# Row-paired index and window logits on TensorE, reordered q-split work on GpSimd, and attention-head evacuation moved one step earlier

A Trainium2 kernel in raw Bass, reviewed for correctness before it was run.

## The reference

~~~python
import math
import jax, jax.numpy as jnp
from jax import lax
import numpy as np
D_MODEL = 1024
BATCH = 1
SEQ = 512
DEPTH = 2
N_MIXERS = 2
N_HEADS = 16
A_LATENT = 128
A_VHEAD = 64
IDX_HEADS = 8
IDX_DIM = 64
TOPK_MAX = 256
Q_BLOCK = 128
B_KV_HEADS = 2
B_HEAD_DIM = 64
WINDOW = 128
D_FF = ((8 * D_MODEL + 3 * 256 - 1) // (3 * 256)) * 256
REL_BUCKETS = 32
REL_MAX_DIST = 128
EPS = 1e-6
A_SIZES = [N_HEADS * A_LATENT, A_LATENT, IDX_HEADS * IDX_DIM, IDX_DIM, IDX_HEADS]
A_IN = sum(A_SIZES)
B_SIZES = [N_HEADS * B_HEAD_DIM, B_KV_HEADS * B_HEAD_DIM, B_KV_HEADS * B_HEAD_DIM]
B_IN = sum(B_SIZES)
N_A_LAYERS = (DEPTH + 1) // 2
N_B_LAYERS = DEPTH // 2
kernel_name = "hybrid_dsa_swa_sink_t5bias_swiglu"
def _split(proj, sizes):
    offs, o = [], 0
    for s in sizes[:-1]:
        o += s
        offs.append(o)
    return jnp.split(proj, offs, axis=-1)
def rms_norm(x, g):
    xf = x.astype(jnp.float32)
    y = xf * lax.rsqrt(jnp.mean(xf * xf, axis=-1, keepdims=True) + EPS)
    return (y * g.astype(jnp.float32)).astype(x.dtype)
def rel_bucket(rel):
    n = jnp.maximum(rel, 0)
    max_exact = REL_BUCKETS // 2
    nf = jnp.maximum(n, max_exact).astype(jnp.float32)
    large = max_exact + (jnp.log(nf / max_exact) / math.log(REL_MAX_DIST / max_exact)
                         * (REL_BUCKETS - max_exact)).astype(jnp.int32)
    large = jnp.minimum(large, REL_BUCKETS - 1)
    return jnp.where(n < max_exact, n, large)
def dsa_mixer(h, w_in, latent_g, w_uv, w_out, rel_bias):
    B, T, _ = h.shape
    H, R = N_HEADS, A_LATENT
    k_sel = min(TOPK_MAX, T // 4)
    nblk = T // Q_BLOCK
    q_lat, c_kv, q_idx, k_idx, w_idx = _split(h @ w_in, A_SIZES)
    q_lat = q_lat.reshape(B, T, H, R)
    q_idx = q_idx.reshape(B, T, IDX_HEADS, IDX_DIM)
    c_kv = rms_norm(c_kv, latent_g)
    w_idx = w_idx * (IDX_HEADS ** -0.5)
    def to_blocks(a):
        return jnp.moveaxis(a.reshape((B, nblk, Q_BLOCK) + a.shape[2:]), 1, 0)
    s_pos = jnp.arange(T)
    def block(args):
        i, qlb, qib, wib = args
        t_pos = i * Q_BLOCK + jnp.arange(Q_BLOCK)
        dots = jnp.einsum('bqjd,bsd->bqjs', qib, k_idx) * (IDX_DIM ** -0.5)
        score = jnp.einsum('bqj,bqjs->bqs', wib, jax.nn.relu(dots)).astype(jnp.float32)
        causal = s_pos[None, :] <= t_pos[:, None]
        score = jnp.where(causal[None], score, -jnp.inf)
        _, idx = lax.top_k(score, k_sel)
        valid = idx <= t_pos[None, :, None]
        kv = jax.vmap(lambda c, ix: c[ix])(c_kv, idx)
        logits = jnp.einsum('bqhr,bqkr->bhqk', qlb, kv).astype(jnp.float32) * (R ** -0.5)
        bias = rel_bias[rel_bucket(t_pos[None, :, None] - idx)]
        logits = logits + jnp.transpose(bias, (0, 3, 1, 2)).astype(jnp.float32)
        logits = jnp.where(valid[:, None], logits, -jnp.inf)
        p = jax.nn.softmax(logits, axis=-1).astype(kv.dtype)
        return jnp.einsum('bhqk,bqkr->bqhr', p, kv)
    o = lax.map(block, (jnp.arange(nblk), to_blocks(q_lat), to_blocks(q_idx), to_blocks(w_idx)))
    o = jnp.moveaxis(o, 0, 1).reshape(B, T, H, R)
    o = jnp.einsum('bthr,hrd->bthd', o, w_uv).reshape(B, T, H * A_VHEAD)
    return o @ w_out
def swa_mixer(h, w_in, b_in, sinks, w_out, b_out, rel_bias):
    B, T, _ = h.shape
    W, G, KV, Dh = WINDOW, N_HEADS // B_KV_HEADS, B_KV_HEADS, B_HEAD_DIM
    nb = T // W
    q, k, v = _split(h @ w_in + b_in, B_SIZES)
    q = q.reshape(B, nb, W, KV, G, Dh)
    k = k.reshape(B, nb, W, KV, Dh)
    v = v.reshape(B, nb, W, KV, Dh)
    def with_prev(a):
        prev = jnp.pad(a, ((0, 0), (1, 0), (0, 0), (0, 0), (0, 0)))[:, :-1]
        return jnp.concatenate([prev, a], axis=2)
    kk, vv = with_prev(k), with_prev(v)
    logits = jnp.einsum('bnqkgd,bnskd->bnkgqs', q, kk).astype(jnp.float32) * (Dh ** -0.5)
    rel = (W + jnp.arange(W))[:, None] - jnp.arange(2 * W)[None, :]
    in_win = (rel >= 0) & (rel < W)
    key_exists = (jnp.arange(nb)[:, None] * W + jnp.arange(2 * W)[None, :] - W) >= 0
    mask = in_win[None] & key_exists[:, None, :]
    bias = rel_bias[rel_bucket(rel)].reshape(W, 2 * W, KV, G)
    logits = logits + jnp.transpose(bias, (2, 3, 0, 1)).astype(jnp.float32)
    logits = jnp.where(mask[None, :, None, None], logits, -jnp.inf)
    sink = jnp.broadcast_to(sinks.reshape(KV, G)[None, None, :, :, None, None].astype(jnp.float32),
                            logits.shape[:-1] + (1,))
    p = jax.nn.softmax(jnp.concatenate([logits, sink], axis=-1), axis=-1)[..., :-1]
    o = jnp.einsum('bnkgqs,bnskd->bnqkgd', p.astype(vv.dtype), vv)
    return o.reshape(B, T, N_HEADS * Dh) @ w_out + b_out
def swiglu(h, w_gate_up, w_down):
    g, u = jnp.split(h @ w_gate_up, 2, axis=-1)
    return (jax.nn.silu(g) * u) @ w_down
def setup_inputs(seed: int = 0) -> dict:
    key = jax.random.key(seed)
    ks = jax.random.split(key, 20)
    f = jnp.float32
    def w(k, shape, fan_in):
        return jax.random.normal(k, shape, f) * (fan_in ** -0.5)
    def gain(k, shape):
        return 1.0 + 0.02 * jax.random.normal(k, shape, f)
    return {
        "x": jax.random.normal(ks[0], (BATCH, SEQ, D_MODEL), f),
        "rel_bias": 0.5 * jax.random.normal(ks[1], (REL_BUCKETS, N_HEADS), f),
        "attn_norm": gain(ks[2], (DEPTH, D_MODEL)),
        "ffn_norm": gain(ks[3], (DEPTH, D_MODEL)),
        "final_norm": gain(ks[4], (D_MODEL,)),
        "a_w_in": w(ks[5], (N_A_LAYERS, D_MODEL, A_IN), D_MODEL),
        "a_latent_norm": gain(ks[6], (N_A_LAYERS, A_LATENT)),
        "a_w_uv": w(ks[7], (N_A_LAYERS, N_HEADS, A_LATENT, A_VHEAD), A_LATENT),
        "a_w_out": w(ks[8], (N_A_LAYERS, N_HEADS * A_VHEAD, D_MODEL), N_HEADS * A_VHEAD),
        "b_w_in": w(ks[9], (N_B_LAYERS, D_MODEL, B_IN), D_MODEL),
        "b_b_in": 0.02 * jax.random.normal(ks[10], (N_B_LAYERS, B_IN), f),
        "b_sinks": 0.5 * jax.random.normal(ks[11], (N_B_LAYERS, N_HEADS), f),
        "b_w_out": w(ks[12], (N_B_LAYERS, N_HEADS * B_HEAD_DIM, D_MODEL), N_HEADS * B_HEAD_DIM),
        "b_b_out": 0.02 * jax.random.normal(ks[13], (N_B_LAYERS, D_MODEL), f),
        "ffn_w_gate_up": w(ks[14], (DEPTH, D_MODEL, 2 * D_FF), D_MODEL),
        "ffn_w_down": w(ks[15], (DEPTH, D_FF, D_MODEL), D_FF),
    }
def reference(x, rel_bias, attn_norm, ffn_norm, final_norm,
              a_w_in, a_latent_norm, a_w_uv, a_w_out,
              b_w_in, b_b_in, b_sinks, b_w_out, b_b_out,
              ffn_w_gate_up, ffn_w_down):
    for layer in range(DEPTH):
        j = layer // N_MIXERS
        h = rms_norm(x, attn_norm[layer])
        if layer % N_MIXERS == 0:
            x = x + dsa_mixer(h, a_w_in[j], a_latent_norm[j], a_w_uv[j], a_w_out[j], rel_bias)
        else:
            x = x + swa_mixer(h, b_w_in[j], b_b_in[j], b_sinks[j], b_w_out[j], b_b_out[j], rel_bias)
        h = rms_norm(x, ffn_norm[layer])
        x = x + swiglu(h, ffn_w_gate_up[layer], ffn_w_down[layer])
    return rms_norm(x, final_norm)
_drawn_inputs = setup_inputs
def setup_inputs(seed=0):
    import zlib
    import numpy as np
    out = dict(_drawn_inputs(seed))
    spreads = {}
    factors = {'ffn_norm': 2.842,
     'final_norm': 8.289,
     'a_latent_norm': 6.796,
     'b_b_in': 21.914,
     'b_sinks': 31.51,
     'b_b_out': 18.451}
    for name, (base, spread) in spreads.items():
        noise = np.random.default_rng([zlib.crc32(name.encode()), seed]).standard_normal(out[name].shape)
        drawn = base * np.exp(spread * noise) if base else spread * noise
        out[name] = __import__('jax').numpy.asarray(drawn.astype(out[name].dtype))
    for name, factor in factors.items():
        out[name] = (out[name] * factor).astype(out[name].dtype)
    return out
~~~

## The kernel before

This version passed the check below.

Parts that the change does not touch are left out, as marked.

~~~python
from contextlib import ExitStack
import numpy as np
import concourse.bass as bass
from concourse import mybir
F32 = mybir.dt.float32
F32R = mybir.dt.float32r
ALU = mybir.AluOpType
ACT = mybir.ActivationFunctionType
P = 128
D = 1024
T = 512
DM = D // P
NB = T // P
FF = 2816
FT = FF // P
H = 16
R = 128
DH = 64
JI = 8
TOPK = 128
BUCKETS, MAX_DIST = 32, 128
EPS = 1e-6
BIG = 1e30
TAKEN = -3e38
A_CKV, A_QI, A_KI = H * R, H * R + R, H * R + R + JI * DH
OFF = [0, P, 3 * P, 6 * P]
CAUSAL = 10 * P
OFFB = [0, P, 3 * P, 5 * P]
WIN = 7 * P
C_ID, C_DUP, C_CAUSAL, C_WIN, C_HOT = 0, P, 2 * P, 3 * P, 5 * P
GLEN = 640
C_END = C_HOT + GLEN
# ... lines 33 to 36 left out
SLOT = 2048
KD = FT // 2
CUT_WIDE, CUT_DOWN = (1024, 2048), (768, KD * P)
# ... lines 40 to 50 left out
Q_OF_STEP = {0: 3, 1: 4, 3: 5, 4: 6, 5: 7}
# ... lines 52 to 69 left out
def trunk(nc, x_in, rel_bias, par_in, a_w_in, a_w_uv, a_w_out, b_w_in, b_sinks, b_w_out,
          w_gate_up, w_down, consts, bias_row, bias_toep, out):
    ctx = ExitStack()
    with ctx:
        def sb(name, shape, dt=F32, where=ctx):
            return where.enter_context(nc.sbuf_tensor(name, shape, dt))
        def sem(name):
            return ctx.enter_context(nc.semaphore(name))
# ... lines 78 to 181 left out
        ps = ctx.enter_context(nc.psum_tensor("ps", [P, 8, T], F32))
# ... lines 183 to 186 left out
        G_ATTN, G_FFN, G_FINAL, B_IN, B_OUT, G_LAT = (0, 8), (16, 24), 32, 40, 50, 58
        GAIN = [G_ATTN[0], G_FFN[0], G_ATTN[1], G_FFN[1]]
# ... lines 189 to 241 left out
        TAB = 16
# ... lines 243 to 253 left out
        def _(sp):
            def slab(n, it, src):
                for dst, s in src(n % 2):
                    if n >= 2:
                        sp.wait_ge(lo_done, 2 * (n - 1) + 4 * it)
                    sp.dma_start(dst, s).then_inc(raw_full[n % 2], 16)
            def wide(w, c0):
                def src(slot):
# ... lines 262 to 292 left out
            aw = a_w_in[0].rearrange("(k p) n -> p k n", p=P)
            sp.dma_start(r0[:, :, 0:DH + JI], aw[:, :, A_KI:A_KI + DH + JI]).then_inc(raw_full[0], 16)
            sp.dma_start(r0[:, :, P:2 * P], aw[:, :, A_CKV:A_CKV + R]).then_inc(raw_full[0], 16)
            slab(1, 0, wide(a_w_in[0], A_QI))
# ... lines 297 to 333 left out
            def bo_slab(n):
                v = raw[:, n % 2, :].rearrange("p (k n) -> p k n", k=DM)
                c0 = (n - S_BO) * 256
                for a in range(2):
                    sp.wait_ge(lo_done, 2 * (n - 1))
                    sp.dma_start(v[a * DH:(a + 1) * DH, :, :],
                                 b_w_out[0, a * 512:(a + 1) * 512, c0:c0 + 256]
                                 .rearrange("(k p) n -> p k n", p=DH)).then_inc(raw_full[n % 2], 16)
            pair_in(0)
            pair_in(1)
# ... lines 344 to 359 left out
        def _(pool):
            def split_lo_half(n, half, it=0):
                pool.wait_ge(hi_done, 2 * n + half + 1 + 4 * it)
                nc.gpsimd.tensor_tensor(pieces(w_lo, n)[half], pieces(raw, n)[half],
                                        pieces(w_hi, n)[half].bitcast(F32), ALU.subtract)\
                    .then_inc(lo_done, 1)
            def split_lo(n, it=0):
                for half in range(2):
                    split_lo_half(n, half, it)
            nc.gpsimd.memset(ones[:, :], 1.0).then_inc(set_up, 1)
            nc.gpsimd.memset(eps[:, :], EPS).then_inc(set_up, 1)
            nc.gpsimd.memset(ss[:, :], 0.0).then_inc(set_up, 1)
            nc.gpsimd.memset(raw[:, 0, :].rearrange("p (k n) -> p k n", k=DM)[:, :, DH + JI:P], 0.0)\
                .then_inc(set_up, 1)
            nc.gpsimd.memset(work[:, :], 0.0).then_inc(set_up, 1)
            pool.wait_ge(tab_in, TAB)
            pool.wait_ge(set_up, 5)
            for i in range(1, NB):
                d = OFF[i] - P + i * P
                nc.gpsimd.tensor_tensor(work[:, d:d + P], work[:, d:d + P], causal, ALU.subtract)\
                    .then_inc(acc_zero, 1)
            for n in range(S_A2 + 2):
                split_lo(n)
            def q_part(h):
                if h == 0:
                    pool.wait_ge(row_out, 16)
                pool.wait_ge(qh_done, h + 1)
                nc.gpsimd.tensor_tensor(q_lo[:, h, :], q_new[h % 2], q_hi[:, h, :].bitcast(F32),
                                        ALU.subtract).then_inc(ql_done, 1)
            for i in range(6):
                q_part(2 * i)
                q_part(2 * i + 1)
                split_lo(S_A2 + 2 + i)
                if i == 1:
                    pool.wait_ge(uvh_done, 1)
                    nc.gpsimd.tensor_tensor(uv_lo[:, :, :], uv_raw[:, :, :], uv_hi[:, :, :].bitcast(F32),
                                            ALU.subtract).then_inc(uvl_done, 1)
            for h in range(12, H):
                q_part(h)
            def normalise(h):
                par = h % 2
                pool.wait_ge(rinv_done, h + 1)
                for i in reversed(range(NB)):
                    at = prob[par][:, OFF[i]:OFF[i] + (i + 1) * P]
                    nc.gpsimd.tensor_scalar(at, at, rinv[:, par, i:i + 1], None, ALU.mult).then_inc(nrm_done, 1)
            for k in range(1, H + 1):
                normalise(k - 1)
                if k in (13, 14):
                    split_lo_half(S_AO, k - 13)
            for n in range(S_AO + 1, S_F0 + 2):
                split_lo(n)
            def feed_forward(s_gu, s_d):
                with pool.Fori(0, (FT - 2) // 2) as i:
                    for v in range(2):
                        split_lo(s_gu + 2 + v, i)
                split_lo(s_d)
                split_lo(s_d + 1)
                with pool.Fori(0, (2 * DM - 2) // 2) as i:
                    for v in range(2):
                        split_lo(s_d + 2 + v, i)
            feed_forward(S_F0, S_D0)
            split_lo(S_BK)
            split_lo(S_BK + 1)
            pool.wait_ge(unit_done, U_BK)
            nc.gpsimd.memset(v_hi[:, :, :, :].bitcast(F32), 0.0).then_inc(pad_done, 1)
            nc.gpsimd.memset(v_lo[:, :, :, :].bitcast(F32), 0.0).then_inc(pad_done, 1)
            split_lo(S_BQ + 1)
            for j in range(DM):
                par = j % 2
                pool.wait_ge(bqh_done, j + 1)
                nc.gpsimd.tensor_tensor(bq_lo[:, par, :], bq_raw[:, par, :],
                                        bq_hi[:, par, :].bitcast(F32), ALU.subtract).then_inc(bql_done, 1)
                for a in range(2):
                    if j >= 2:
                        pool.wait_ge(bneg_done, 8 * (j - 1))
                    pool.wait_ge(btoep_full[par], 32 * (j // 2 + 1))
                    nc.gpsimd.tensor_tensor(b_bm[:, par, a, :], b_toep[:, par, a, :], window, ALU.add)\
                        .then_inc(bbias_done, 1)
                if j in (0, 2, 5, 7):
                    split_lo(S_BQ + 2 + j // 2)
            for n in range(S_BO + 2, S_F1 + 2):
                split_lo(n)
            feed_forward(S_F1, S_D1)
        @block.tensor
        def _(pe):
            def mm3(dst, wh, wl, xh, xl, start, stop, **kw):
                nc.tensor.matmul(dst, wh, xh, start=start, stop=False, **kw)
                nc.tensor.matmul(dst, wh, xl, start=False, stop=False, **kw)
                return nc.tensor.matmul(dst, wl, xh, start=False, stop=stop, **kw)
            def tile(dst, n, it, col, ncol, rhs_hi, rhs_lo, k0=0, nk=DM, start=True, stop=True):
                second = 0 if S_BQ <= n < S_BO else (CUT_DOWN if nk == KD else CUT_WIDE)[0] // ncol
                for k in range(nk):
                    if col == 0 and k in (0, second):
                        pe.wait_ge(lo_done, 2 * n + 1 + (k >= second) + 4 * it)
                    c = k * ncol + col
                    last = mm3(dst, w_hi[:, n % 2, c:c + P], w_lo[:, n % 2, c:c + P],
                               rhs_hi(k0 + k), rhs_lo(k0 + k), start and k == 0, stop and k == nk - 1)
                last.then_inc(unit_done, 1)
            def first_tiles(dst, n, e):
                for k in range(DM):
                    if k in (0, CUT_WIDE[0] // 256):
                        pe.wait_ge(lo_done, 2 * n + 1 + (k > 0))
                    pe.wait_ge(xlo_done, DM * e + k + 1)
                    for u in range(2):
                        c = k * 256 + u * P
                        last = mm3(dst[u], w_hi[:, n % 2, c:c + P], w_lo[:, n % 2, c:c + P],
                                   xh(k), xl(k), k == 0, k == DM - 1)
                        if k == DM - 1:
                            last.then_inc(unit_done, 1)
            def xh(k):
                return xs_hi[:, k * T:(k + 1) * T]
            def xl(k):
                return xs_lo[:, k * T:(k + 1) * T]
            def norm_sum(e):
                pe.wait_ge(ss_done, DM * (e + 1))
                nc.tensor.matmul(ps[:, 6, :], ones[:, :], ss[:, :], start=True, stop=True).then_inc(ss_sum, 1)
            pe.wait_ge(tab_in, TAB)
            pe.wait_ge(small_in, 16)
            nc.tensor.transpose(ps[:, 7, 0:59], par_rows[:, :], ident[0:59, 0:59]).then_inc(par_t, 1)
            for m in range(DM):
                if m == 0:
# ... lines 481 to 483 left out
                for t in range(NB):
                    last = nc.tensor.transpose(ps[:, m % 4, t * P:(t + 1) * P],
                                               x_tok[:, t, m * P:(m + 1) * P], ident)
                last.then_inc(x_tr, 1)
            pe.wait_ge(hot_in, 32)
            pe.wait_ge(rel_one, 1)
            nc.tensor.matmul(ps[0:H, 5, :], rel_sb[:, :], hot[:, 0:T], start=True, stop=True).then_inc(g_mm, 1)
            nc.tensor.matmul(ps[0:H, 4, 0:GLEN - T], rel_sb[:, :], hot[:, T:GLEN], start=True, stop=True).then_inc(g_mm, 1)
            pe.wait_ge(x_new, 6)
            first_tiles((ps[:, 0, :], ps[:, 1, :]), 0, 0)
            pe.wait_ge(set_up, 3)
            norm_sum(0)
            tile(ps[:, 2, :], 1, 0, 0, 256, xh, xl)
            tile(ps[:, 3, :], 1, 0, P, 256, xh, xl)
            pe.wait_ge(kw_done, 2)
            nc.tensor.matmul(ps[:, 4, :], dup, kw[0:DH, :], start=True, stop=True).then_inc(ki_dup, 1)
            for i in range(1, NB):
                last = nc.tensor.transpose(ps[:, 7, i * JI:(i + 1) * JI], kw[DH:DH + JI, i * P:(i + 1) * P],
                                           ident[DH:DH + JI, DH:DH + JI])
            last.then_inc(w_tr, 1)
            pe.wait_ge(craw_done, 1)
            tile(ps[:, 0, :], 2, 0, 0, 256, xh, xl)
            tile(ps[:, 1, :], 2, 0, P, 256, xh, xl)
            pe.wait_ge(ki_l, 1)
            for i in range(1, NB):
                h = i - 1
                n = S_A2 + h // 2
                pe.wait_ge(qa_done, h + 1)
                pe.wait_ge(lo_done, 2 * n + 2)
                for j in range(JI):
                    d = h * JI + j
                    if d >= 4:
                        pe.wait_ge(relu_done, d - 3)
                    if d < 4:
                        pe.wait_ge(qi_l, d + 1)
                    r = slice(DH * (j % 2), DH * (j % 2) + DH)
                    mm3(ps[:, (d + 2) % 4, 0:(i + 1) * P], qi_hi[r, j // 2, i * P:(i + 1) * P],
                        qi_lo[r, j // 2, i * P:(i + 1) * P], ki_hi[r, 0:(i + 1) * P],
                        ki_lo[r, 0:(i + 1) * P], True, True).then_inc(dots, 1)
                    c = j * 256 + (h % 2) * P
                    last = mm3(ps[:, 4 + h % 2, :], w_hi[:, n % 2, c:c + P], w_lo[:, n % 2, c:c + P],
                               xh(j), xl(j), j == 0, j == DM - 1)
                last.then_inc(unit_done, 1)
            pe.wait_ge(csq_done, 1)
            nc.tensor.matmul(ps[:, 6, :], ones[:, :], sq[:, 0, :], start=True, stop=True).then_inc(css_sum, 1)
            pe.wait_ge(relu_done, 3 * JI)
            pe.wait_ge(qa_done, 4)
            tile(ps[:, 3, :], S_A2 + 1, 0, P, 256, xh, xl)
            def q_tile(v, i):
                pe.wait_ge(qa_done, 4 * i + v + 3)
                tile(ps[:, v, :], S_A2 + 2 + v // 2, i, (v % 2) * P, 256, xh, xl)
            with pe.Fori(0, 2) as i:
                for v in range(4):
                    q_tile(v, i)
            for v in range(3):
                q_tile(v, 2)
            tile(ps[:, 3, :], S_A2 + 7, 0, P, 256, xh, xl)
            def out_first(s0, hi, lo, done, ks, per=1):
                for k in ks:
                    pe.wait_ge(done, per * (k + 1))
                    pe.wait_ge(lo_done, 2 * s0 + 2)
                    for u in range(2):
                        c = k * 256 + u * P
                        last = mm3(ps[:, u, :], w_hi[:, s0 % 2, c:c + P], w_lo[:, s0 % 2, c:c + P],
                                   hi[:, k, :], lo[:, k, :], k == 0, k == DM - 1)
                        if k == DM - 1:
# ... lines 550 to 556 left out
            def values(j):
# ... lines 558 to 563 left out
                mm3(ps[:, 4 + s, :], cT_hi[:, s * P:(s + 1) * P], cT_lo[:, s * P:(s + 1) * P],
                    uv_hi[:, h0:h0 + 8, :], uv_lo[:, h0:h0 + 8, :], True, True).then_inc(av_mm, 1)
            def logits(k):
                if k == 0:
# ... lines 568 to 674 left out
            def b_project(u):
# ... lines 676 to 678 left out
                for k in range(DM):
                    c = k * 256 + (u % 2) * P
                    last = mm3(ps[:, 4, :], w_hi[:, n % 2, c:c + P], w_lo[:, n % 2, c:c + P],
                               xh(k), xl(k), k == 0, k == DM - 1)
                last.then_inc(unit_done, 1)
            def b_turn(h2, a, k):
                par = k % 2
                for b in range(2):
                    pe.wait_ge(bnrm_done, 4 * (2 * h2 + a) + 3 + b)
                    if k >= 3 or a == 1:
                        pe.wait_ge(bptl_done, 4 * h2 + 2 * a - 1 + b)
                    for s in (2 * b, 2 * b + 1):
                        c0 = (s % 2) * 2 * P
                        own = OFFB[s] + (P if s else 0)
                        last = nc.tensor.transpose(ps[:, 5 + b, c0:c0 + P], b_prob[:, par, a, own:own + P], ident)
                        if s < NB - 1:
                            nxt = OFFB[s + 1]
                            last = nc.tensor.transpose(ps[:, 5 + b, c0 + P:c0 + 2 * P],
                                                       b_prob[:, par, a, nxt:nxt + P], ident)
                    last.then_inc(bpt_done, 1)
            b_project(2)
            pe.wait_ge(bkl_done, 1)
            pe.wait_ge(bqr_done, 2)
            def b_step(k):
                par = k % 2
                if 2 <= k < DM + 2:
                    h2 = k - 2
                    b_turn(h2, 0, k)
                for a in range(2):
                    if k < DM:
                        if a == 0:
                            pe.wait_ge(bql_done, k + 1)
                        r = slice(a * DH, (a + 1) * DH)
                        for b in range(2):
                            if k >= 1:
                                pe.wait_ge(bneg_done, 8 * (k - 1) + 4 * a + 2 * b + 2)
                            for i in (2 * b, 2 * b + 1):
                                n = P if i == 0 else 2 * P
                                c0 = (0, P, 0, 2 * P)[i]
                                k0 = max(i - 1, 0) * P
                                last = mm3(ps[:, 2 * a + b, c0:c0 + n], bq_hi[r, par, i * P:(i + 1) * P],
                                           bq_lo[r, par, i * P:(i + 1) * P], bk_hi[r, k0:k0 + n],
                                           bk_lo[r, k0:k0 + n], True, True)
                            last.then_inc(blg_done, 1)
                if 2 <= k < DM + 2:
                    b_turn(h2, 1, k)
                if k in Q_OF_STEP:
                    b_project(Q_OF_STEP[k])
                if k == DM:
                    pe.wait_ge(bneg_done, 8 * DM)
                if k >= DM:
                    out_first(S_BO, bo_hi, bo_lo, bol_done, range(2 * (k - DM) + 2, 2 * (k - DM) + 4))
                if 2 <= k < DM + 2:
                    for a in range(2):
                        for s in range(NB):
                            if s % 2 == 0:
                                pe.wait_ge(bptl_done, 4 * h2 + 2 * a + s // 2 + 1)
                            if a == 0 and s == 0 and k == 2:
                                pe.wait_ge(vl_done, 2)
                            if a == 0 and s == 0 and k >= 3:
                                pe.wait_ge(bol_done, h2)
                            n = 2 * P if s < NB - 1 else P
                            last = mm3(ps[:, 7, s * P:s * P + n], v_hi[:, a, s, :], v_lo[:, a, s, :],
                                       bpt_hi[:, a, s * 2 * P:s * 2 * P + n], bpt_lo[:, a, s * 2 * P:s * 2 * P + n],
                                       a == 0 and s == 0, a == 1 and s == NB - 1, skip_group_check=True)
                    last.then_inc(bo_done, 1)
            for k in range(DM + 2):
                b_step(k)
                if k == DM - 1:
                    pe.wait_ge(bneg_done, 8 * DM - 4)
                    out_first(S_BO, bo_hi, bo_lo, bol_done, range(0, 2))
            out_first(S_BO, bo_hi, bo_lo, bol_done, range(6, DM))
# ... lines 751 to 753 left out
            for t in range(NB):
                last = nc.tensor.matmul(ps[:, 6, t:t + 1], ss[:, t * P:(t + 1) * P], ones[:, 0:1],
                                        start=True, stop=True)
            last.then_inc(ss_sum, 1)
        @block.scalar
        def _(act):
# ... lines 760 to 762 left out
            def split_half(n, half, it=0, after=0):
                if half == 0:
                    act.wait_ge(raw_full[n % 2], 32 * (n // 2 + 1) + 32 * it)
                    if n >= 2:
                        act.wait_ge(unit_done, after)
                nc.scalar.copy(pieces(w_hi, n)[half], pieces(raw, n)[half]).then_inc(hi_done, 1)
            def split_after(m, it=0):
                split_hi(m + 2, it, units_through(m) + (1 if is_down(m) else 2) * 2 * it)
# ... lines 771 to 811 left out
            act.wait_ge(ki_dup, 1)
            nc.scalar.copy(ki_hi, ps[:, 4, :]).then_inc(ki_h, 1)
            for u in range(2):
                act.wait_ge(unit_done, u + 3)
                nc.scalar.copy(qi_hi[:, u, :], ps[:, 2 + u, :]).then_inc(qi_h, 1)
            split_after(1)
            for u in range(2):
                act.wait_ge(unit_done, u + 5)
                nc.scalar.copy(qi_hi[:, 2 + u, :], ps[:, u, :]).then_inc(qi_h, 1)
            split_after(2)
            def q_head(h):
# ... lines 823 to 827 left out
            for i in range(1, NB):
                for j in range(JI):
                    d = (i - 1) * JI + j
                    act.wait_ge(dots, d + 1)
                    if d >= 4:
                        act.wait_ge(acc_done, d - 3)
                    nc.scalar.activation(relu[:, d % 4, 0:(i + 1) * P], ps[:, (d + 2) % 4, 0:(i + 1) * P],
                                         ACT.Relu).then_inc(relu_done, 1)
                if i == 2:
                    split_after(S_A2)
# ... lines 838 to 845 left out
            act.wait_ge(uv_full, 16)
            act.wait_ge(acc_done, 3 * JI)
            nc.scalar.copy(uv_hi[:, :, :], uv_raw[:, :, :]).then_inc(uvh_done, 1)
            act.wait_ge(tab_in, TAB)
            nc.scalar.copy(ident_r[:, :], ident).then_inc(id_done, 1)
            q_head(2)
            for i in range(5):
                split_after(S_A2 + 1 + i)
                q_head(2 * i + 3)
                q_head(2 * i + 4)
            for h in range(13, H):
                q_head(h)
            def value_hi(j):
                s, h0 = j % 4, 8 * (j // 4)
                act.wait_ge(av_mm, j + 1)
                nc.scalar.copy(v_slot(w_hi, h0, s), ps[:, 4 + s, :]).then_inc(av_h, 1)
            def split_late(n, half, heads):
                act.wait_ge(raw_full[n % 2], 32 * (n // 2 + 1))
                act.wait_ge(o_done, heads)
                nc.scalar.copy(pieces(w_hi, n)[half], pieces(raw, n)[half]).then_inc(hi_done, 1)
            def turned_hi(h):
                par = h % 2
                for t, (b, c0, n) in enumerate(((2, 7 * P, 3 * P), (1, 4 * P, 3 * P), (0, 0, 4 * P))):
                    act.wait_ge(pt_done, 3 * h + t + 1)
                    if h >= 2 and t == 0:
                        act.wait_ge(o_done, h - 1)
                    nc.scalar.copy(pt_hi[:, par, c0:c0 + n], ps[:, 3 + b, 0:n]).then_inc(pth_done, 1)
            def exponents(k):
                par = k % 2
                for i in range(NB):
                    at = prob[par][:, OFF[i]:OFF[i] + (i + 1) * P]
                    act.wait_ge(neg_done, 4 * k + i + 1)
                    nc.scalar.activation(at, at, ACT.Exp, bias=low[:, par, i:i + 1], scale=-1.0,
                                         accum_out=rsum[:, par, i:i + 1]).then_inc(exp_done, 1)
            def heads_hi(h):
                act.wait_ge(o_done, h + 1)
                nc.scalar.copy(oT_hi[own(h), h // 2, :], ps[own(h), 6 + h % 2, :]).then_inc(oTh_done, 1)
            for k in range(H + 3):
                if 2 <= k < H + 2:
                    turned_hi(k - 2)
                if k >= 4:
                    heads_hi(k - 4)
                if k < H:
                    exponents(k)
                if k < 2:
                    for j in range(4 * k, 4 * k + 4):
                        value_hi(j)
                if k in (12, 13):
                    split_late(S_AO, k - 12, 8)
            heads_hi(H - 1)
            for half in range(2):
                split_late(S_AO + 1, half, H)
            def out_proj(s0, e):
                with act.Fori(0, 2) as i:
                    for v in range(2):
                        split_after(s0 + v, i)
                        for u in range(2):
                            new_x(e, 2 * v + u + 4 * i, u, GAIN[e])
            def feed_forward(layer, e, s_gu, s_d):
                norm(e)
                load_table(ACT.Silu)
                def ff_tile(j, it=0):
                    split_after(s_gu + j, it)
                    t = FT * layer + j + 2 * it
                    act.wait_ge(gate_done, t + 1)
                    nc.scalar.activation(silu[:, :], gate[:, :], ACT.Silu).then_inc(silu_done, 1)
                    n0 = held(act, t + 1)
                    act.wait_ge(tab_in, TAB)
# ... lines 914 to 921 left out
                def down_tile(m, it=0):
# ... lines 923 to 925 left out
                    if e + 1 < 4:
                        new_x(e + 1, m + 2 * it, m % 2, GAIN[e + 1])
                    else:
                        last_x(m, it)
                def last_x(m, it):
# ... lines 931 to 968 left out
            act.wait_ge(kvb_done, 1)
            nc.scalar.copy(bk_hi[:, :], kv[:, 0, :]).then_inc(bkh_done, 1)
            act.wait_ge(nqb_done, 1)
            def b_bias(u):
# ... lines 973 to 975 left out
            def b_q(j):
                if j >= 2:
                    act.wait_ge(blg_done, 4 * (j - 1))
                act.wait_ge(bqa_done, j + 1)
                nc.scalar.copy(bq_hi[:, j % 2, :], bq_raw[:, j % 2, :]).then_inc(bqh_done, 1)
            b_bias(0)
            b_q(0)
# ... lines 983 to 992 left out
            def b_step(k):
# ... lines 994 to 1009 left out
                for a in range(2):
                    if k < DM:
                        for i in range(NB):
                            n = P if i == 0 else 2 * P
                            at = b_prob[:, par, a, OFFB[i]:OFFB[i] + n]
                            act.wait_ge(bneg_done, 8 * k + 4 * a + i + 1)
                            nc.scalar.activation(at, at, ACT.Exp, bias=b_low[:, par, a, i:i + 1], scale=-1.0,
                                                 accum_out=b_rsum[:, par, a, i:i + 1])
# ... lines 1018 to 1037 left out
        def _(dve):
            def lo_part(dst, src, hi, done):
                nc.vector.tensor_tensor(dst, src, hi, ALU.subtract).then_inc(done, 1)
            def new_x(e, m, par, gain=None):
                c = DM * e + m
# ... lines 1043 to 1084 left out
            dve.wait_ge(unit_done, 1)
            nc.vector.tensor_tensor(kw[0:DH, :], ps[0:DH, 0, :], rstd[0:DH, :], ALU.mult).then_inc(kw_done, 1)
            nc.vector.tensor_copy(kw[DH:DH + JI, :], ps[DH:DH + JI, 0, :]).then_inc(kw_done, 1)
            dve.wait_ge(unit_done, 2)
            nc.vector.tensor_tensor(c_raw, ps[:, 1, :], rstd[:, :], ALU.mult).then_inc(craw_done, 1)
# ... lines 1090 to 1103 left out
            def topk_round(r):
                for i in range(1, NB):
                    n0 = held(dve, 6 * r + 1)
                    dve.wait_ge(acc_done, 3 * JI)
                    dve.wait_ge(topk, n0)
                    nc.vector.max(top8[:, i - 1, :], work[:, OFF[i] - P:OFF[i] - P + (i + 1) * P])\
                        .then_inc(topk, 1)
                for i in range(1, NB):
                    row = work[:, OFF[i] - P:OFF[i] - P + (i + 1) * P]
                    n0 = held(dve, 6 * r + 1 + i)
                    dve.wait_ge(acc_done, 3 * JI)
                    dve.wait_ge(topk, n0)
                    nc.vector.match_replace(out=row, in_to_replace=top8[:, i - 1, :], in_values=row,
# ... lines 1117 to 1119 left out
            for i in range(1, NB):
                n = (i + 1) * P
                row = work[:, OFF[i] - P:OFF[i] - P + n]
                for j in range(JI):
                    d = (i - 1) * JI + j
                    dve.wait_ge(relu_done, d + 1)
                    if j:
                        dve.wait_ge(acc_done, d)
# ... lines 1128 to 1170 left out
            def value_lo(j):
                s, h0 = j % 4, 8 * (j // 4)
                dve.wait_ge(av_h, j + 1)
                lo_part(v_slot(w_lo, h0, s), ps[:, 4 + s, :], v_slot(w_hi, h0, s).bitcast(F32), av_l)
            def turned_lo(h):
                par = h % 2
                for t, (b, c0, n) in enumerate(((2, 7 * P, 3 * P), (1, 4 * P, 3 * P), (0, 0, 4 * P))):
                    dve.wait_ge(pth_done, 3 * h + t + 1)
                    lo_part(pt_lo[:, par, c0:c0 + n], ps[:, 3 + b, 0:n],
                            pt_hi[:, par, c0:c0 + n].bitcast(F32), ptl_done)
            def heads_lo(h):
                dve.wait_ge(oTh_done, h + 1)
                lo_part(oT_lo[own(h), h // 2, :], ps[own(h), 6 + h % 2, :],
                        oT_hi[own(h), h // 2, :].bitcast(F32), oTl_done)
            def invert(h):
                dve.wait_ge(exp_done, 4 * h + 4)
                nc.vector.reciprocal(rinv[:, h % 2, :], rsum[:, h % 2, :]).then_inc(rinv_done, 1)
            for k in range(H + 3):
                if 1 <= k <= H:
                    invert(k - 1)
                if k >= 4:
                    heads_lo(k - 4)
                if 2 <= k < H + 2:
                    turned_lo(k - 2)
                if k < H:
                    lowest(k)
                if k < 2:
                    for j in range(4 * k, 4 * k + 4):
                        value_lo(j)
            heads_lo(H - 1)
            def out_proj(u0, e, bias):
                with dve.Fori(0, 2) as i:
                    for v in range(4):
                        m = v + 4 * i
                        dve.wait_ge(unit_done, u0 + 1 + m)
                        if bias is None:
                            nc.vector.tensor_tensor(x[:, m, :], ps[:, v, :], x[:, m, :], ALU.add)\
                                .then_inc(x_new, 1)
                        else:
                            nc.vector.scalar_tensor_tensor(x[:, m, :], ps[:, v, :],
                                                           params[:, bass.ds(bias + m, 1)], x[:, m, :],
                                                           ALU.add, ALU.add).then_inc(x_new, 1)
                        new_x(e, m, v % 2, GAIN[e])
            def feed_forward(layer, e, u_gu, u_d):
                norm(e)
                def ff_tile(v, it):
                    t = FT * layer + v + 2 * it
                    b = 2 * v
# ... lines 1219 to 1256 left out
            def b_scale(u):
# ... lines 1258 to 1260 left out
                else:
                    dve.wait_ge(bql_done, u - 1)
                nc.vector.scalar_tensor_tensor(bq_raw[:, u % 2, :], ps[:, 2 + u if u < 2 else 4, :],
                                               -float(DH) ** -0.5, rstd[:, :], ALU.mult, ALU.mult)\
# ... lines 1265 to 1268 left out
            for a in range(2):
                lo_part(v_lo[:, a, :, a * DH:(a + 1) * DH],
                        ps[:, 7, :].rearrange("p (s c) -> p s c", s=NB)[:, :, a * DH:(a + 1) * DH],
                        v_hi[:, a, :, a * DH:(a + 1) * DH].bitcast(F32), vl_done)
            b_scale(2)
            def b_step(k):
# ... lines 1275 to 1280 left out
                        if k >= 2:
                            dve.wait_ge(bsinkp_done, 2 * (k - 1))
                        for two, one in ((sink2, sink), (nsink2, nsink)):
                            nc.vector.tensor_copy(two[:, par, a:a + 1], one[:, bass.ds(j, 1)])\
                                .then_inc(bsink2_done, 1)
                def lo_heads(a):
                    for b, n in enumerate((4 * P, 3 * P)):
                        c0 = b * 4 * P
                        dve.wait_ge(bpth_done, 4 * (k - 2) + 2 * a + b + 1)
                        lo_part(bpt_lo[:, a, c0:c0 + n], ps[:, 5 + b, 0:n],
                                bpt_hi[:, a, c0:c0 + n].bitcast(F32), bptl_done)
                if 2 <= k < DM + 2:
                    lo_heads(0)
                for a in range(2):
                    if k < DM:
                        for i in range(NB):
                            n = P if i == 0 else 2 * P
                            c0 = (0, P, 0, 2 * P)[i]
                            dve.wait_ge(blg_done, 4 * k + 2 * a + i // 2 + 1)
                            dve.wait_ge(bbias_done, 2 * k + a + 1)
                            dve.wait_ge(bsink2_done, 4 * k + 4)
                            if k >= 2:
                                dve.wait_ge(bpt_done, 4 * (k - 2) + 2 * a + 2)
                            nc.vector.tensor_tensor_reduce(
                                out=b_prob[:, par, a, OFFB[i]:OFFB[i] + n], in0=ps[:, 2 * a + i // 2, c0:c0 + n],
                                in1=b_bm[:, par, a, 2 * P - n:2 * P], scale=1.0, scalar=nsink2[:, par, a:a + 1],
                                op0=ALU.add, op1=ALU.min, accum_out=b_low[:, par, a, i:i + 1])\
                                .then_inc(bneg_done, 1)
                if 2 <= k < DM + 2:
                    lo_heads(1)
                for a in range(2):
                    if 1 <= k < DM + 1:
                        p1 = 1 - par
                        dve.wait_ge(bsinkp_done, 2 * k - 1 + a)
                        nc.vector.tensor_tensor(b_rsum[:, p1, a, :], b_rsum[:, p1, a, :], b_sinkp[:, p1, a, :],
                                                ALU.add).then_inc(brs_done, 1)
                        dve.wait_ge(brs_done, 2 * k - 1 + a)
                        nc.vector.reciprocal(b_rinv[:, p1, a, :], b_rsum[:, p1, a, :]).then_inc(brinv_done, 1)
                        for i in range(NB):
                            n = P if i == 0 else 2 * P
                            if i == 0:
                                dve.wait_ge(brinv_done, 2 * k - 1 + a)
# ... lines 1323 to 1341 left out
_INS = ['x', 'rel_bias', 'parameter_rows', 'a_w_in', 'a_w_uv', 'a_w_out', 'b_w_in', 'b_sinks', 'b_w_out',
# ... lines 1343 to 1347 left out
def kernel(**inputs):
# ... lines 1349 to 1354 left out
    for name in _INS:
        a = np.ascontiguousarray(inputs[name])
        arrays[f"in_{name}"] = a
        args.append(nc.dram_tensor(f"in_{name}", a.shape, F32, kind="ExternalInput").ap())
    arrays["in_tables"] = tables()
    args.append(nc.dram_tensor("in_tables", (P, C_END), F32, kind="ExternalInput").ap())
    args.append(nc.dram_tensor("bias_row", (H, GLEN), F32, kind="Internal").ap())
    args.append(nc.dram_tensor("bias_toep", (H, P, T), F32, kind="Internal").ap())
    args.append(nc.dram_tensor("out_x", (1, T, D), F32, kind="ExternalOutput").ap())
# ... lines 1364 to 1367 left out
~~~

## The change

The change interleaves the two 64-row matmul chains of a head pair through `mm3_two`, so that both halves of the PE array can work together in the index dots and in the sliding-window logits. GpSimd now splits each weight slab before the q heads that ScalarE produces after that slab, so TensorE gets its next weights sooner. ScalarE and VectorE evacuate each finished attention head one pipeline step earlier, after that step's exponent or minimum work. Semaphore counts are adapted to paired completion.

~~~diff
--- before.py
+++ after.py
@@ -385,17 +385,20 @@
                     pool.wait_ge(row_out, 16)
                 pool.wait_ge(qh_done, h + 1)
                 nc.gpsimd.tensor_tensor(q_lo[:, h, :], q_new[h % 2], q_hi[:, h, :].bitcast(F32),
                                         ALU.subtract).then_inc(ql_done, 1)
-            for i in range(6):
-                q_part(2 * i)
+            split_lo(S_A2 + 2)
+            for h in range(3):
+                q_part(h)
+            for i in range(1, 6):
+                split_lo(S_A2 + 2 + i)
                 q_part(2 * i + 1)
-                split_lo(S_A2 + 2 + i)
-                if i == 1:
+                q_part(2 * i + 2)
+                if i == 2:
                     pool.wait_ge(uvh_done, 1)
                     nc.gpsimd.tensor_tensor(uv_lo[:, :, :], uv_raw[:, :, :], uv_hi[:, :, :].bitcast(F32),
                                             ALU.subtract).then_inc(uvl_done, 1)
-            for h in range(12, H):
+            for h in range(13, H):
                 q_part(h)
             def normalise(h):
                 par = h % 2
                 pool.wait_ge(rinv_done, h + 1)
@@ -445,8 +448,13 @@
             def mm3(dst, wh, wl, xh, xl, start, stop, **kw):
                 nc.tensor.matmul(dst, wh, xh, start=start, stop=False, **kw)
                 nc.tensor.matmul(dst, wh, xl, start=False, stop=False, **kw)
                 return nc.tensor.matmul(dst, wl, xh, start=False, stop=stop, **kw)
+            def mm3_two(dst, wh, wl, xh, xl):
+                for w, x, first, end in ((wh, xh, True, False), (wh, xl, False, False), (wl, xh, False, True)):
+                    for u in range(2):
+                        last = nc.tensor.matmul(dst[u], w[u], x[u], start=first, stop=end)
+                return last
             def tile(dst, n, it, col, ncol, rhs_hi, rhs_lo, k0=0, nk=DM, start=True, stop=True):
                 second = 0 if S_BQ <= n < S_BO else (CUT_DOWN if nk == KD else CUT_WIDE)[0] // ncol
                 for k in range(nk):
                     if col == 0 and k in (0, second):
@@ -509,21 +517,24 @@
                 h = i - 1
                 n = S_A2 + h // 2
                 pe.wait_ge(qa_done, h + 1)
                 pe.wait_ge(lo_done, 2 * n + 2)
-                for j in range(JI):
+                for j in range(0, JI, 2):
                     d = h * JI + j
                     if d >= 4:
-                        pe.wait_ge(relu_done, d - 3)
+                        pe.wait_ge(relu_done, d - 2)
                     if d < 4:
-                        pe.wait_ge(qi_l, d + 1)
-                    r = slice(DH * (j % 2), DH * (j % 2) + DH)
-                    mm3(ps[:, (d + 2) % 4, 0:(i + 1) * P], qi_hi[r, j // 2, i * P:(i + 1) * P],
-                        qi_lo[r, j // 2, i * P:(i + 1) * P], ki_hi[r, 0:(i + 1) * P],
-                        ki_lo[r, 0:(i + 1) * P], True, True).then_inc(dots, 1)
-                    c = j * 256 + (h % 2) * P
-                    last = mm3(ps[:, 4 + h % 2, :], w_hi[:, n % 2, c:c + P], w_lo[:, n % 2, c:c + P],
-                               xh(j), xl(j), j == 0, j == DM - 1)
+                        pe.wait_ge(qi_l, d + 2)
+                    r = (slice(0, DH), slice(DH, P))
+                    n_keys = (i + 1) * P
+                    mm3_two([ps[:, (d + u + 2) % 4, 0:n_keys] for u in range(2)],
+                            [qi_hi[q, j // 2, i * P:(i + 1) * P] for q in r],
+                            [qi_lo[q, j // 2, i * P:(i + 1) * P] for q in r],
+                            [ki_hi[q, 0:n_keys] for q in r], [ki_lo[q, 0:n_keys] for q in r]).then_inc(dots, 2)
+                    for k in (j, j + 1):
+                        c = k * 256 + (h % 2) * P
+                        last = mm3(ps[:, 4 + h % 2, :], w_hi[:, n % 2, c:c + P], w_lo[:, n % 2, c:c + P],
+                                   xh(k), xl(k), k == 0, k == DM - 1)
                 last.then_inc(unit_done, 1)
             pe.wait_ge(csq_done, 1)
             nc.tensor.matmul(ps[:, 6, :], ones[:, :], sq[:, 0, :], start=True, stop=True).then_inc(css_sum, 1)
             pe.wait_ge(relu_done, 3 * JI)
@@ -703,24 +714,23 @@
                 par = k % 2
                 if 2 <= k < DM + 2:
                     h2 = k - 2
                     b_turn(h2, 0, k)
-                for a in range(2):
-                    if k < DM:
-                        if a == 0:
-                            pe.wait_ge(bql_done, k + 1)
-                        r = slice(a * DH, (a + 1) * DH)
-                        for b in range(2):
-                            if k >= 1:
-                                pe.wait_ge(bneg_done, 8 * (k - 1) + 4 * a + 2 * b + 2)
-                            for i in (2 * b, 2 * b + 1):
-                                n = P if i == 0 else 2 * P
-                                c0 = (0, P, 0, 2 * P)[i]
-                                k0 = max(i - 1, 0) * P
-                                last = mm3(ps[:, 2 * a + b, c0:c0 + n], bq_hi[r, par, i * P:(i + 1) * P],
-                                           bq_lo[r, par, i * P:(i + 1) * P], bk_hi[r, k0:k0 + n],
-                                           bk_lo[r, k0:k0 + n], True, True)
-                            last.then_inc(blg_done, 1)
+                if k < DM:
+                    pe.wait_ge(bql_done, k + 1)
+                    r = (slice(0, DH), slice(DH, P))
+                    for b in range(2):
+                        if k >= 1:
+                            pe.wait_ge(bneg_done, 8 * (k - 1) + 4 + 2 * b + 2)
+                        for i in (2 * b, 2 * b + 1):
+                            n = P if i == 0 else 2 * P
+                            c0 = (0, P, 0, 2 * P)[i]
+                            k0 = max(i - 1, 0) * P
+                            last = mm3_two([ps[:, 2 * a + b, c0:c0 + n] for a in range(2)],
+                                           [bq_hi[q, par, i * P:(i + 1) * P] for q in r],
+                                           [bq_lo[q, par, i * P:(i + 1) * P] for q in r],
+                                           [bk_hi[q, k0:k0 + n] for q in r], [bk_lo[q, k0:k0 + n] for q in r])
+                        last.then_inc(blg_done, 2)
                 if 2 <= k < DM + 2:
                     b_turn(h2, 1, k)
                 if k in Q_OF_STEP:
                     b_project(Q_OF_STEP[k])
@@ -882,18 +892,17 @@
                 nc.scalar.copy(oT_hi[own(h), h // 2, :], ps[own(h), 6 + h % 2, :]).then_inc(oTh_done, 1)
             for k in range(H + 3):
                 if 2 <= k < H + 2:
                     turned_hi(k - 2)
-                if k >= 4:
-                    heads_hi(k - 4)
                 if k < H:
                     exponents(k)
+                if k >= 3:
+                    heads_hi(k - 3)
                 if k < 2:
                     for j in range(4 * k, 4 * k + 4):
                         value_hi(j)
                 if k in (12, 13):
                     split_late(S_AO, k - 12, 8)
-            heads_hi(H - 1)
             for half in range(2):
                 split_late(S_AO + 1, half, H)
             def out_proj(s0, e):
                 with act.Fori(0, 2) as i:
@@ -1187,18 +1196,17 @@
                 nc.vector.reciprocal(rinv[:, h % 2, :], rsum[:, h % 2, :]).then_inc(rinv_done, 1)
             for k in range(H + 3):
                 if 1 <= k <= H:
                     invert(k - 1)
-                if k >= 4:
-                    heads_lo(k - 4)
                 if 2 <= k < H + 2:
                     turned_lo(k - 2)
                 if k < H:
                     lowest(k)
+                if k >= 3:
+                    heads_lo(k - 3)
                 if k < 2:
                     for j in range(4 * k, 4 * k + 4):
                         value_lo(j)
-            heads_lo(H - 1)
             def out_proj(u0, e, bias):
                 with dve.Fori(0, 2) as i:
                     for v in range(4):
                         m = v + 4 * i
@@ -1295,9 +1303,9 @@
                     if k < DM:
                         for i in range(NB):
                             n = P if i == 0 else 2 * P
                             c0 = (0, P, 0, 2 * P)[i]
-                            dve.wait_ge(blg_done, 4 * k + 2 * a + i // 2 + 1)
+                            dve.wait_ge(blg_done, 4 * k + 2 * (i // 2) + 2)
                             dve.wait_ge(bbias_done, 2 * k + a + 1)
                             dve.wait_ge(bsink2_done, 4 * k + 4)
                             if k >= 2:
                                 dve.wait_ge(bpt_done, 4 * (k - 2) + 2 * a + 2)
~~~

## The check

The check is the build for the chip, then a run in the instruction-level simulator with its race detector on. The run must end, and the outputs must be finite and agree with the reference within bounds. The ways it can end:

A. it passes
B. a data race: two accesses to the same memory (SBUF, PSUM or DRAM) that nothing orders, a PSUM bank conflict among them
C. a semaphore race: a wait that different increments can meet, or an increment or clear that is not ordered with a wait and can change what the wait sees
D. deadlock or hang: instructions wait on each other for ever, whether the build finds the cycle, the simulator stops, or the run times out
E. NaN or inf turns up in an output or on the way
F. wrong values: finite, but they differ from the reference by more than the check allows
G. a read of memory that was never written or still holds another tile's data, or an access out of bounds
H. the build refuses the kernel: no space, an operand or instruction that the hardware rules do not allow, or a check of the builder such as low-precision accumulation
I. the chip stops the program with an error

## The review, before the run

**Index dots.** Dot d uses bank `(d+2)%4`. The pair d, d+1 replaces dots d-4 and d-3, so `relu_done >= d-2` is exact. For d = 0 and 2, `qi_l >= d+2` gives 2 and 4, which frees banks 2/3 and then 0/1. One `then_inc(dots, 2)` sits on the pair's last matmul. TensorE completes matmuls in order (the Trainium skill, "TensorE: Matmul & The Clock Gate"), so it covers both banks. ScalarE's `dots >= d+1` still holds, with 24 in total. The open chains are in different banks, so neither `start` clears the other's bits.

**Window logits.** Heads a=0 and a=1 use banks b and 2+b. The reuse wait `8*(k-1)+4+2*b+2` covers the later head, and VectorE produces in a-major order, so it covers a=0 too. `blg_done` reaches 4k+2 after b=0 and 4k+4 after b=1. This matches VectorE's `4*k + 2*(i//2) + 2` and ScalarE's `4*(j-1)`. For k>=3, `b_turn(h2, 0, k)` already waits for VectorE work later than all of step k-1's minima, so there is no cycle.

**Attention heads.** `heads_hi(k-3)` and `heads_lo(k-3)` cover heads 0..15 for k = 3..18. `heads_lo(h-2)` runs at step h+1, still before `turned_lo(h)` at step h+2, so bank 6/7 reuse ordered through `ptl_done` survives. Neither engine waits on its own later work.

**GpSimd order, liveness.** The q parts are 0..2, then 3..12 in pairs, then 13..15: all sixteen. The slabs are S_A2+2..S_A2+7. This follows ScalarE's visible order, and no cycle appears. `uv_lo` moves after q_part(6), and `uvh_done` is raised before `q_head(2)`.

**GpSimd order, implied ordering: least trust.** `lo_done` used to carry more than the weight split. Before, `split_lo(S_A2+7)` followed q_part(10) and q_part(11). q_part(11) waits `qh_done >= 12`, so head 11 had left PSUM. Now `split_lo(S_A2+7)` follows only q_part(10), and q_part(11) comes after it.

The place that can depend on this is the last q tile, `tile(ps[:, 3, :], S_A2 + 7, 0, P, 256, xh, xl)`. It writes head 15 into bank 3, which held head 11. It has no `qa_done` wait, and with col = P it has no `lo_done` wait. Its protection is what head 14 waited for: `qa_done >= 13` and the split of slab S_A2+7.

The `qa_done` producers are not shown, so their offset must be inferred. The two-bank phase waits h+1, and the four-bank phase waits `4*i+v+3` = h-1. Both are exactly tight if two increments precede head 0: head h then waits for head h-2 or head h-4. Under that count 13 proves heads 0..10 only, and head 15 would need 14.

The old GpSimd order supplied the missing fact; the new one does not. ScalarE's split of S_A2+7 also precedes `q_head(11)`, and `unit_done` shows only that head 11 was written. TensorE's write of bank 3 and the evacuation of head 11 would then be unordered, which is a data race and a possible bank conflict. If only one increment precedes head 0, 13 proves head 11 and the tile is safe. The tight reading is more likely.

**Smaller doubts.** A compute increment of 2 appears nowhere else in the visible code. Shapes, row slices and dtypes match the old matmuls, every accumulation keeps its order, and no new uninitialised read appears.

Chances: A 29%, B 54%, C 2%, D 6%, E 1%, F 2%, G 1%, H 4%, I 1%.

Forecast: B.

## The result

The version failed with a data race.

~~~text
PsumBankConflict: PSUM bank conflict (core 0): PE WRITE(ps) and the earlier DVE READ(ps) both use PSUM bank 3, partitions 0-31, and nothing orders them: the earlier instruction is DVE instruction #152 and engine PE is only synchronized with DVE instructions through #145. Two engines may not access one 2048-byte PSUM bank within the same 32-partition quadrant at the same time, reads included and whether or not their bytes overlap (here partitions 0-127 on DVE and 0-127 on PE): the bank is one single-ported RAM per partition and the hardware does not arbitrate. On trn2 the NEFF runs to completion and NRT reports TRAINIUM_NC_ERROR_TYPE_PSUM_COLLISION (NRT_EXEC_COMPLETED_WITH_ERR, code 1004), a colliding read can return corrupted data and a colliding Activation or DVE write is mostly dropped; measured for every pairing of a PE write, an Activation read or write and a DVE read or write in one block, clean across quadrants and across banks. Order the two with a semaphore wait, or put them on different banks. (neuron-cc's scheduler fences such pairs, in a pass concourse does not run; Tile serializes the accesses to each PSUM bank.)
Prior Instruction I-6516 : DVE TensorScalarPtr wait:S[ql_done]>=R[DVE_tmp_6447] out=[dt.float32@q_odd_set:[[512, 128], [1, 512]]] in=[dt.float32@ps_set+1536:[[4096, 128], [1, 512]], -0.08838834764831845, dt.float32@rstd_set:[[512, 128], [1, 512]]] op0=AluOpType.mult reverse0=False op1=AluOpType.mult reverse1=False apply_transpose=False is_tensor_scalar_addr=False is_scalar_tensor_tensor=True is_tensor_tensor_scan=False negate_second_output=False  update:S[qa_done]++1
Current Instruction I-1424 :  PE Matmult out=[dt.float32@ps_set+1536:[[4096, 128], [1, 512]]] in=[dt.float32r@xs_hi_set:[[4096, 128], [1, 512]], dt.float32r@w_hi_set+128:[[4096, 128], [1, 128]]] start_tensor_calc=True stop_tensor_calc=False tile_size=(128, 128) tile_position=(0, 0) 
~~~

## The repair

A later version passed the same check. Against the failing version:

~~~diff
--- before.py
+++ after.py
@@ -540,21 +540,20 @@
             pe.wait_ge(relu_done, 3 * JI)
             pe.wait_ge(qa_done, 4)
             tile(ps[:, 3, :], S_A2 + 1, 0, P, 256, xh, xl)
             def q_tile(v, i):
                 pe.wait_ge(qa_done, 4 * i + v + 3)
                 tile(ps[:, v, :], S_A2 + 2 + v // 2, i, (v % 2) * P, 256, xh, xl)
             with pe.Fori(0, 2) as i:
                 for v in range(4):
                     q_tile(v, i)
-            for v in range(3):
+            for v in range(4):
                 q_tile(v, 2)
-            tile(ps[:, 3, :], S_A2 + 7, 0, P, 256, xh, xl)
             def out_first(s0, hi, lo, done, ks, per=1):
                 for k in ks:
                     pe.wait_ge(done, per * (k + 1))
                     pe.wait_ge(lo_done, 2 * s0 + 2)
                     for u in range(2):
                         c = k * 256 + u * P
                         last = mm3(ps[:, u, :], w_hi[:, s0 % 2, c:c + P], w_lo[:, s0 % 2, c:c + P],
                                    hi[:, k, :], lo[:, k, :], k == 0, k == DM - 1)
                         if k == DM - 1:
~~~

## Why

**What collided.** The output offset `ps_set+1536` is bank 3, at 512 fp32 words per bank. The weights at `w_hi_set+128` with `start_tensor_calc=True` fit the first matmul of a tile with col = P. The earlier access reads bank 3, writes `q_odd_set` and raises `qa_done`, so it is VectorE scaling an odd q head out of PSUM.

The tile is the last q tile, head 15:

`tile(ps[:, 3, :], S_A2 + 7, 0, P, 256, xh, xl)`

Bank 3 held head 11 before it. Heads 3 and 7 used the bank too, but they are ordered: head 14 waits for the split of slab S_A2+7. GpSimd makes that split after `q_part(10)`, which waits `qh_done >= 11`. Head 11 is what remains.

**Why nothing orders it.** The last tile bypasses `q_tile`, so it has no `qa_done` wait. Inside `tile`, the `lo_done` wait runs only under `if col == 0`, and here col is P. The tile inherits whatever head 14 waited for on TensorE:

- `q_tile(2, 2)` waits `qa_done >= 4*2 + 2 + 3 = 13`.
- Its col-0 tile waits `lo_done` for both halves of slab S_A2+7, because slab S_A2+3 with `it` = 2 gives the same count.

Before the change, GpSimd's trip i = 5 ran `q_part(10)`, `q_part(11)`, then `split_lo(S_A2 + 7)`. `q_part(11)` waits `qh_done >= 12`, and head 11 can only be split after VectorE has produced it. The `lo_done` wait therefore also proved that head 11 had left bank 3.

After the change, trip i = 4 ends with `q_part(9)`, `q_part(10)`. Trip i = 5 opens with `split_lo(S_A2 + 2 + i)` and only then runs `q_part(11)`. The same `lo_done` count now proves heads 0 to 10. ScalarE does not help: `split_after(S_A2 + 5)`, which splits S_A2+7, stands before `q_head(11)`.

So the GpSimd reorder broke the ordering, and the tile without a wait had been relying on it.

**The repair.** It extends the loop to `for v in range(4)` and drops the special tile. `q_tile(3, 2)` uses bank 3, column P, and slab S_A2+3 with `it` = 2. That slab has the same slot parity as S_A2+7, and neither form has a `lo_done` wait at that column. The matmuls are therefore the same. The only new thing is `pe.wait_ge(qa_done, 14)`.

The failing run shows that 13 does not cover head 11's read. The passing run shows that 14 does. Head 11 therefore raises the count to 14, which fits one increment per head with two increments before head 0. This is a real ordering of write after read, so it cures the fault.

The repair leaves the GpSimd order as the change made it. It also leaves `mm3_two`, the paired counts of `dots` and `blg_done`, and the earlier `heads_hi`/`heads_lo` untouched, and the check then passes. The paired matmuls and the head evacuation do not enter the ordering traced above; the GpSimd order does, and the new wait makes up for it.

**Not settled.** The VectorE code of the q heads is left out, so #145 and #152 cannot be matched to heads by counting, and the source of the two early `qa_done` increments is not visible. Whether the two accesses really overlap in time is not shown either. Head 14's whole tile runs between its `qa_done` wait and head 15, and the second half of that tile runs after its last `lo_done` wait.

## On a chip

It could do harm on a chip: the Trainium skill's page "PSUM — Partial Sum Buffer" says that a TensorE write and a VectorE read in one bank and quadrant at once are not arbitrated, end with status 1004 and mostly give the reader wrong data. It would take VectorE being late with head 11 while TensorE finishes head 14, and nothing shown tells how often that happens.

## The review in hindsight

The review forecast B and named the tile, the bank, both heads and the lost ordering. The deciding step was to ask what else a moved signal had been proving: "`lo_done` used to carry more than the weight split." It then followed `split_lo(S_A2+7)` from behind q_part(11) to behind q_part(10) alone, and saw that the last tile has neither a `qa_done` nor a `lo_done` wait of its own.

The `qa_done` offset could not be read off, since its producers are left out. The review inferred it from the waits being "exactly tight if two increments precede head 0" and concluded that head 15 "would need 14". The repair waits for exactly 14. No flaw shows in it; the reported conflict and the repair agree with its reasoning about this tile.

## What to carry to other kernels

When instructions on one engine are reordered, list every semaphore they raise and ask what each wait on it proved beyond its name, because what the raising engine had waited for before that may be covered too. Look for consumers in a series that skip the wait their siblings have: here the last tile was written out separately and was ordered only by an accident of another engine's sequence. Check, for each reuse of a PSUM bank, that a wait covers every engine's earlier accesses to that bank.
